# A change to a kernel

A Trainium2 kernel in raw Bass. Each change is traced through the code before it is run; then its result is given, and at the end why.

## The inputs

From the reference program:

~~~python
D_MODEL = 2048
BATCH = 1
SEQ = 256
DEPTH = 2
GRID_W = 64
CTX_LEN = 256
N_MIXERS = 2
N_HEADS = 16
N_KV_HEADS = 4
HEAD_DIM = D_MODEL // N_HEADS
KV_GROUP = N_HEADS // N_KV_HEADS
KV_DIM = N_KV_HEADS * HEAD_DIM
QKV_DIM = D_MODEL + 2 * KV_DIM
ROPE_THETA = 10000.0
Q_BLOCK = 128
N_FOURIER_GROUPS = 8
FOURIER_GROUP_DIM = D_MODEL // N_FOURIER_GROUPS
D_FF = 4 * D_MODEL
N_MOD = 6
EPS = 1e-6
N_ATTN_LAYERS = (DEPTH + N_MIXERS - 1) // N_MIXERS
N_FOURIER_LAYERS = DEPTH // N_MIXERS
kernel_name = "hybrid_gqa_fourier_dit_block"
_drawn_inputs = setup_inputs
def setup_inputs(seed: int = 0) -> dict:
    key = jax.random.key(seed)
    ks = jax.random.split(key, 16)
    f32 = jnp.float32
    def normal(k, shape, std):
        return jax.random.normal(k, shape, f32) * std
    return {
        "x": normal(ks[0], (BATCH, SEQ, D_MODEL), 1.0),
        "c": normal(ks[1], (BATCH, D_MODEL), 1.0),
        "ctx": normal(ks[2], (BATCH, CTX_LEN, D_MODEL), 1.0),
        "c_ctx": normal(ks[3], (D_MODEL,), 1.0),
        "ada_w": normal(ks[4], (DEPTH, D_MODEL, N_MOD * D_MODEL), 0.02),
        "ada_b": normal(ks[5], (DEPTH, N_MOD * D_MODEL), 0.05),
        "norm_mix_g": 1.0 + normal(ks[6], (DEPTH, D_MODEL), 0.02),
        "norm_mlp_g": 1.0 + normal(ks[7], (DEPTH, D_MODEL), 0.02),
        "attn_w_qkv": normal(ks[8], (N_ATTN_LAYERS, D_MODEL, QKV_DIM), D_MODEL ** -0.5),
        "attn_q_norm_g": 1.0 + normal(ks[9], (N_ATTN_LAYERS, HEAD_DIM), 0.02),
        "attn_k_norm_g": 1.0 + normal(ks[10], (N_ATTN_LAYERS, HEAD_DIM), 0.02),
        "attn_w_o": normal(ks[11], (N_ATTN_LAYERS, D_MODEL, D_MODEL), D_MODEL ** -0.5),
        "fourier_w_o": normal(ks[12], (N_FOURIER_LAYERS, D_MODEL, D_MODEL), D_MODEL ** -0.5),
        "mlp_w1": normal(ks[13], (DEPTH, D_MODEL, D_FF), D_MODEL ** -0.5),
        "mlp_w2": normal(ks[14], (DEPTH, D_FF, D_MODEL), D_FF ** -0.5),
        "final_norm_g": 1.0 + normal(ks[15], (D_MODEL,), 0.02),
    }
def setup_inputs(seed=0):
    import zlib
    import numpy as np
    out = dict(_drawn_inputs(seed))
    spreads = {}
    factors = {'norm_mix_g': 8.0,
     'norm_mlp_g': 2.786,
     'attn_q_norm_g': 8.0,
     'attn_k_norm_g': 8.0,
     'final_norm_g': 2.774}
    for name, (base, spread) in spreads.items():
        noise = np.random.default_rng([zlib.crc32(name.encode()), seed]).standard_normal(out[name].shape)
        drawn = base * np.exp(spread * noise) if base else spread * noise
        out[name] = __import__('jax').numpy.asarray(drawn.astype(out[name].dtype))
    for name, factor in factors.items():
        out[name] = (out[name] * factor).astype(out[name].dtype)
    return out
~~~

## The kernel

This version passes the check below. Parts that the changes do not touch are left out, as marked.

~~~python
from contextlib import ExitStack
import numpy as np
import concourse.bass as bass
from concourse import mybir
F32 = mybir.dt.float32
F32R = mybir.dt.float32r
ALU = mybir.AluOpType
ACT = mybir.ActivationFunctionType
AX_X = mybir.AxisListType.X
P = 128
D = 2048
KT = D // P
T = 256
HEADS, KV_HEADS, HD = 16, 4, 128
D_FF = 8192
FT = D_FF // P
GRID_W = 64
EPS = 1e-6
ROOT_D = float(D) ** 0.5
ROOT_HD = float(HD) ** 0.5
SCALE = float(HD) ** -0.5
NC = 1024
RAW = 3
SPLIT = 4
LOOKAHEAD = 4
START = 2 * KT
P_KV = START
P_Q = P_KV + 8
P_WO = (P_Q + 16, P_Q + 160)
P_UP = (P_WO[0] + 16, P_WO[1] + 16)
P_DOWN = (P_UP[0] + 64, P_UP[1] + 64)
N_PIECES = P_DOWN[1] + 64
LAST_SLICE = 2 * N_PIECES
SUMS = [(0, 2), (0, 3), (0, 4), (1, 0), (1, 1), (0, 5), (1, 3), (1, 2), (1, 4), (1, 5)]
ROWS = {0: 0, 5: 1, 7: 2, 9: 3}
COLS = {1: 0, 2: 1, 3: 2, 4: 3, 6: 4, 8: 5}
UP_STEPS = {0: (4, 5, 6), 1: (9,)}
def step_slices(l):
    if l == 0:
        return {(0, 44, 85)[j] + (12 * t) // 5: (v, t) for j, v in enumerate(UP_STEPS[0]) for t in range(KT)}
    return {6 * t: (9, t) for t in range(KT)}
def turns(l):
    return {42: 4, 82: 5, 122: 6} if l == 0 else {106: 9}
V_C, V_CC, V_MIX, V_MLP, V_FIN, V_QG, V_KG = 0, 16, 32, 64, 96, 112, 113
N_MISC = 114
def layer_block(nc, x, c, ctx_in, c_ctx, ada_w, ada_b, norm_mix_g, norm_mlp_g, w_qkv, q_g, k_g, w_o,
# ... lines 47 to 49 left out
    def place(name, shape, dt, at):
        return nc.alloc_sbuf_tensor_at(name, shape, dt, offset=at)
    def sb(name, shape, dt=F32):
        at = base[0]
        base[0] += (int(np.prod(shape[1:])) * 4 + 31) // 32 * 32
        return place(name, shape, dt, at)
# ... lines 56 to 64 left out
    w_lo = sb("w_lo", [P, SPLIT, NC], F32R)
    ada_raw = sb("ada_raw", [P, 2, D])
    base_ada_sum = base[0]
    ada_sum = sb("ada_sum", [P, D])
    g_row = sb("g_row", [P, D])
    ident = sb("ident", [P, P])
    ones = sb("ones", [P, P])
# ... lines 72 to 74 left out
    misc = sb("misc", [P, N_MISC])
    silu = sb("silu", [P, KT, 2])
    sig = sb("sig", [P, 32])
    start_sum = sb("start_sum", [P, 2 * KT, 2])
# ... lines 79 to 112 left out
    junk = place("junk", [P, 2, 512], F32, shared + 4096)
    late_row = place("late_row", [P, D], F32, shared + 8192)
    y_rows = place("y_rows", [P, 2, D], F32, shared + 16384)
    hT = place("hT", [P, 4, 2, T], F32, shared + 36864)
    xn = place("xn", [P, 2, D], F32, shared + 49152)
    ps = stack.enter_context(nc.psum_tensor("ps", [P, 8, 512], F32))
    def sem(name):
        return stack.enter_context(nc.semaphore(name))
    raw_in = [sem(f"raw_in{i}") for i in range(RAW)]
    ada_in = [sem(f"ada_in{i}") for i in range(2)]
    small_in = sem("small_in")
    x_in = sem("x_in")
    ctx_rows_in = sem("ctx_rows_in")
    dft_in_sem = sem("dft_in_sem")
    ones_set = sem("ones_set")
    silu4_zero = sem("silu4_zero")
    silu4_ready = sem("silu4_ready")
    start_out = sem("start_out")
    start_T = sem("start_T")
    col_T = sem("col_T")
    row_T = sem("row_T")
    row_ready = sem("row_ready")
    bias_in = sem("bias_in")
    biased = sem("biased")
    hi_ready = sem("hi_ready")
    lo_ready = sem("lo_ready")
    slice_done = sem("slice_done")
    ada_used = sem("ada_used")
    mod_ready = sem("mod_ready")
    vec_T = sem("vec_T")
    vec_ready = sem("vec_ready")
    sig_ready = sem("sig_ready")
    silu_ready = sem("silu_ready")
    start_mods = sem("start_mods")
    a_ready = sem("a_ready")
    rows_T = sem("rows_T")
    rows_out = sem("rows_out")
    sq_ready = sem("sq_ready")
    sq_used = sem("sq_used")
    rms_ready = sem("rms_ready")
    eps_set = sem("eps_set")
    hrms_ready = sem("hrms_ready")
    t_ready = sem("t_ready")
    mod_done = sem("mod_done")
    hhi_ready = sem("hhi_ready")
    h_ready = sem("h_ready")
    k_out = sem("k_out")
    v_out = sem("v_out")
    q_out = sem("q_out")
    hsq_ready = sem("hsq_ready")
    hss_ready = sem("hss_ready")
    dve_step = sem("dve_step")
    hnorm_ready = sem("hnorm_ready")
    hswap_ready = sem("hswap_ready")
    head_ready = sem("head_ready")
# ... lines 168 to 208 left out
    w2_v = [w2[l].rearrange("(k p) (h n) -> k p h n", p=P, h=2) for l in range(2)]
    ada_v = [ada_w[l].rearrange("(t p) (m n) -> m t p n", p=P, n=D) for l in range(2)]
    block = stack.enter_context(nc.Block())
    @block.sync
    def _(sp):
        def load_piece(piece, src):
            if piece >= RAW:
                sp.wait_ge(lo_ready, 2 * (piece - RAW) + 2)
            sp.dma_start(raw[:, piece % RAW, :, :], src).then_inc(raw_in[piece % RAW], 16)
        for n in range(START):
            load_piece(n, ada_v[0][n // KT, n % KT].rearrange("p (k n) -> p k n", k=2))
        for q in range(8):
            load_piece(P_KV + q, wqkv_v[q, :, :, D:D + NC])
        for b in range(2):
            for q in range(8):
                load_piece(P_Q + 8 * b + q, wqkv_v[q, :, :, b * NC:(b + 1) * NC])
        for l in range(2):
            for k in range(KT):
                load_piece(P_WO[l] + k, wo_v[l][k])
            for b in range(16):
                for q in range(4):
                    sp_dst = raw[:, (P_UP[l] + 4 * b + q) % RAW, :, :].rearrange("p h (k n) -> p (h k) n", k=2)
                    sp.wait_ge(lo_ready, 2 * (P_UP[l] + 4 * b + q - RAW) + 2)
                    sp.dma_start(sp_dst, w1_v[l][b, q]).then_inc(raw_in[(P_UP[l] + 4 * b + q) % RAW], 16)
            for k in range(FT):
                load_piece(P_DOWN[l] + k, w2_v[l][k])
        sp.wait_ge(out_done, 16 * 8)
    @block.gpsimd
    def _(pool):
        def load_ada(n, src):
            if n >= 2:
                pool.wait_ge(ada_used, n - 1)
            pool.dma_start(ada_raw[:, n % 2, :], src).then_inc(ada_in[n % 2], 16)
        nc.gpsimd.memset(tick[:, 0:2], 0.0).then_inc(ticked, 1)
        for i, (lay, m) in enumerate(SUMS):
            for t in range(KT):
                load_ada(16 * i + t, ada_v[lay][m, t])
    @block.scalar
    def _(act):
        def split_hi(s):
            piece = s // 2
            act.wait_ge(raw_in[piece % RAW], 16 * (piece // RAW + 1))
            if s >= SPLIT:
                act.wait_ge(slice_done, s - SPLIT + 1)
            act.activation(w_hi[:, s % SPLIT, :], raw[:, piece % RAW, s % 2, :], ACT.Copy).then_inc(hi_ready, 1)
        def split_block(first, hook=None, pieces=8):
            for p in range(pieces):
                if hook:
                    hook(p)
                for s in (first + 2 * p + LOOKAHEAD, first + 2 * p + 1 + LOOKAHEAD):
                    split_hi(s)
        def square_pair(n, i, src):
            if 8 * n + i >= 2:
                act.wait_ge(sq_used, 8 * n + i - 1)
            act.activation(sq[:, i % 2], src[:, 2 * i:2 * i + 2, :], ACT.Square).then_inc(sq_ready, 1)
        def root(n, bank, slot):
            act.wait_ge(sq_used, 8 * n + 8)
            act.activation(rms[:, slot, :], ps[:, bank, 0:T], ACT.Sqrt, bias=eps_col[:, 0:1]).then_inc(rms_ready, 1)
        act.dma_start(vec_rows[0:96, 0, :], ada_b[0].rearrange("(t p) -> t p", p=P)).then_inc(small_in, 16)
        act.dma_start(vec_rows[0:96, 1, :], ada_b[1].rearrange("(t p) -> t p", p=P)).then_inc(small_in, 16)
        for r, n, v in ((V_C, 16, c[0]), (V_CC, 16, c_ctx), (V_FIN, 16, final_g), (V_QG, 1, q_g[0]), (V_KG, 1, k_g[0])):
            act.dma_start(vec_rows[r:r + n, 2, :], v.rearrange("(t p) -> t p", p=P)).then_inc(small_in, 16)
        act.dma_start(vec_rows[V_MIX:V_MIX + 32, 2, :], norm_mix_g.rearrange("l (t p) -> (l t) p", p=P)).then_inc(small_in, 16)
        act.dma_start(vec_rows[V_MLP:V_MLP + 32, 2, :], norm_mlp_g.rearrange("l (t p) -> (l t) p", p=P)).then_inc(small_in, 16)
        act.dma_start(ident[:, :], ident_in).then_inc(small_in, 16)
        act.dma_start(swap[:, :], swap_in).then_inc(small_in, 16)
        act.dma_start(g_row[0:1, :], ada_b[0:1, 2 * D:3 * D]).then_inc(bias_in, 16)
        act.dma_start(rope[:, :, :], rope_in.rearrange("a p t -> p a t")).then_inc(small_in, 16)
        act.dma_start(x_tm[:, :, :], x[0].rearrange("(a p) d -> p a d", p=P)).then_inc(x_in, 16)
# ... lines 278 to 282 left out
        act.wait_ge(silu4_zero, 1)
        act.activation(silu4[:, :, 0:4:2], silu[:, :, :], ACT.Copy).then_inc(silu4_ready, 1)
        def start_rows_out(m):
            act.wait_ge(slice_done, 32 * (m + 1))
            act.activation(start_rows[:, m * D:(m + 1) * D], ps[0:4, 4:8, :].rearrange("p b n -> p (b n)"),
                           ACT.Copy).then_inc(start_out, 1)
        def start_hook(n):
            if n == 16:
                act.wait_ge(rows_T, 16)
                start_rows_out(0)
            if n >= 16:
                st = (n - 16) // 8
                if n % 8 == 0:
                    act.wait_ge(rows_out, 8 * st + 8)
                square_pair(st, n % 8, (xT, ctxT)[st])
        for s in range(LOOKAHEAD):
            split_hi(s)
        split_block(0, start_hook, pieces=START)
        start_rows_out(1)
        root(0, 2, 0)
        root(1, 3, 1)
        def both(i):
            for n, dst, shift in ((0, h_hi, mod_col), (1, hc_hi, modc_col)):
                c0 = 2 * i + n
                act.wait_ge(t_ready, c0 + 1)
                for k in range(2):
                    kt = 2 * i + k
                    act.activation(tn[:, n, k], tn[:, n, k], ACT.Identity, bias=shift[:, kt:kt + 1],
                                   scale=a_col[:, n, kt:kt + 1]).then_inc(mod_done, 1)
                act.wait_ge(mod_done, 2 * (c0 + 1))
                act.activation(dst[:, 2 * i:2 * i + 2, :], tn[:, n], ACT.Copy).then_inc(hhi_ready, 1)
        act.wait_ge(a_ready, 2)
        both(0)
        split_block(2 * P_KV, lambda p: both(p + 1) if p < 7 else None)
        act.wait_ge(slice_done, 2 * P_Q)
        for g in range(KV_HEADS):
            act.activation(kT[:, g, :], ps[:, g, :], ACT.Copy).then_inc(k_out, 1)
        def row_out(i, blocks, bank0):
            for b in blocks:
                act.wait_ge(row_T, 4 * ROWS[i] + b + 1)
                act.activation(g_row[:, 512 * b:512 * (b + 1)], ps[:, bank0 + b, :], ACT.Copy).then_inc(row_ready, 1)
        row_out(0, range(4), 4)
        def head_src(r):
            return kT[:, r, :] if r < 4 else qT[:, 2 * (r - 4):2 * (r - 4) + 2, :].rearrange("p a t -> p (a t)")
        def head_square(r):
            if r < 4:
                act.wait_ge(k_out, 4)
            else:
                act.wait_ge(q_out, 4 if r < 8 else 8)
            if r >= 2:
                act.wait_ge(hss_ready, r - 1)
            act.activation(hsq[:, r % 2, :], head_src(r), ACT.Square).then_inc(hsq_ready, 1)
        def head_root(r, bank):
            act.wait_ge(hss_ready, r + 1)
            if r:
                act.wait_ge(hnorm_ready, r)
            act.activation(hrms[:, :], ps[:, bank, :], ACT.Sqrt, bias=eps_col[:, 1:2]).then_inc(hrms_ready, 1)
        def head_hook(r0, bank):
            return lambda p: head_square(r0 + p // 2) if p % 2 == 0 else head_root(r0 + p // 2, bank)
        split_block(2 * P_Q, head_hook(0, 5))
        for b in range(2):
            act.wait_ge(slice_done, 2 * P_Q + 16 * (b + 1))
            for i in range(4):
                act.activation(qT[:, 8 * b + 2 * i:8 * b + 2 * i + 2, :].rearrange("p a t -> p (a t)"),
                               ps[:, 4 * b + i, :], ACT.Copy).then_inc(q_out, 1)
            if b == 0:
                split_block(2 * P_Q + 16, head_hook(4, 1))
        for n in range(37):
            if n < 32:
# ... lines 352 to 372 left out
        def square_bank(q, j):
            act.wait_ge(x_blk, 8 * q + j + 1)
            if 8 * q + j >= 2:
                act.wait_ge(sq_done, 8 * q + j - 1)
            act.activation(junk[:, j % 2, :], x_tm[:, j // 4, 512 * (j % 4):512 * (j % 4 + 1)], ACT.Square,
                           accum_out=ss[:, j:j + 1]).then_inc(sq_done, 1)
        def root_of(q, tt):
            act.wait_ge(ss_ready, 2 * q + tt + 1)
            act.activation(rstd[:, tt, 1:2], rstd[:, tt, 0:1], ACT.Sqrt, bias=eps_col[:, 2:3],
                           scale=1.0 / D).then_inc(root_ready, 1)
        def modulate(q, i, bank, shift, gained):
            act.wait_ge(xT_ready, 8 * q + i + 1)
            if i == 0:
                act.wait_ge(a_ready, gained)
            if 8 * q + i >= 4:
                act.wait_ge(hl_ready, 8 * q + i - 3)
            for k in range(2):
                kt = 2 * i + k
                act.activation(hT[:, i % 4, k, :], ps[:, bank, k * T:(k + 1) * T], ACT.Identity, bias=shift[:, kt:kt + 1],
                               scale=a_col[:, q + 2, kt:kt + 1]).then_inc(hT_ready, 1)
        def stage_end(q, next_first):
            for j in range(4):
                square_bank(q, j)
            root_of(q, 0)
            square_bank(q, 4)
            square_bank(q, 5)
            if next_first:
                split_hi(next_first)
            square_bank(q, 6)
            square_bank(q, 7)
            root_of(q, 1)
        for l in range(2):
# ... lines 405 to 444 left out
            def b_half(blk):
                bank0 = 4 * (blk % 2)
                rows = u[:, 4 * blk:4 * blk + 4, :]
                act.wait_ge(slice_done, 2 * P_UP[l] + 8 * (blk + 1))
                act.activation(rows, ps[:, bank0:bank0 + 4, T:2 * T], ACT.Copy).then_inc(b_out, 1)
            def relu_square(blk):
                rows = u[:, 4 * blk:4 * blk + 4, :]
                act.wait_ge(ab_ready, 16 * l + blk + 1)
                act.activation(rows, rows, ACT.Relu).then_inc(relu_ready, 1)
                act.wait_ge(relu_ready, 16 * l + blk + 1)
                act.activation(rows, rows, ACT.Square).then_inc(u_ready, 1)
            for s in range(128):
# ... lines 457 to 465 left out
                if l == 0 and s == 46:
                    act.dma_start(g_row[0:1, :], ada_b[0:1, 5 * D:6 * D]).then_inc(bias_in, 16)
                if l == 1 and s == 8:
                    act.dma_start(g_row[0:1, :], ada_b[1:2, 5 * D:6 * D]).then_inc(bias_in, 16)
                if s in turns(l) and turns(l)[s] in ROWS:
                    row_out(turns(l)[s], range(4), 4 * ((blk + 1) % 2))
            first = 2 * P_DOWN[l]
            def u_hi(i):
                if i < 8:
                    act.wait_ge(slice_done, first - 8 + i + 1)
                else:
                    act.wait_ge(slice_done, first + 4 * (i - 8) + 4)
                slot = 2 * (i % 8)
                act.activation(h_hi[:, slot:slot + 2, :], u[:, 2 * i:2 * i + 2, :], ACT.Copy).then_inc(uhi_ready, 1)
# ... lines 480 to 486 left out
            relu_square(15)
            split_hi(first + 3)
            for s in range(124):
                if s % 4 == 0 and s // 4 + 3 < 32:
                    if s // 4 + 3 == 30:
                        act.wait_ge(u_ready, 16 * l + 16)
                    u_hi(s // 4 + 3)
                split_hi(first + s + LOOKAHEAD)
                if l == 0 and s == 80:
                    act.wait_ge(ulo_ready, 8)
                    act.dma_start(late_row[0:1, :], ada_b[1:2, 2 * D:3 * D]).then_inc(bias_in, 16)
                if l == 1 and s == 80:
                    act.wait_ge(ulo_ready, 32 + 8)
                    act.dma_start(late_row[:, :], final_g.partition_broadcast(P)).then_inc(fin_in, 16)
            stage_end(2 * l + 1, 2 * P_WO[1] if l == 0 else None)
        for tt in range(2):
            for b in range(4):
                act.wait_ge(fin_out, 4 * tt + b + 1)
                act.dma_start(out[0, tt * P:(tt + 1) * P, 512 * b:512 * (b + 1)],
                              y_rows[:, tt, 512 * b:512 * (b + 1)]).then_inc(out_done, 16)
    @block.vector
    def _(dve):
        def split_lo(s):
            dve.wait_ge(hi_ready, s + 1)
            nc.vector.tensor_tensor(w_lo[:, s % SPLIT, :], raw[:, s // 2 % RAW, s % 2, :],
                                    w_hi[:, s % SPLIT, :].bitcast(F32), ALU.subtract).then_inc(lo_ready, 1)
        def ada_step(v, t):
            n = KT * v + t
            dve.wait_ge(ada_in[n % 2], 16 * (n // 2 + 1))
            if t == 0 and v - 1 in ROWS:
                dve.wait_ge(row_T, 4 * ROWS[v - 1] + 4)
            if n > 0:
                dve.wait_ge(ada_used, n)
            col = silu[:, t, 0:1]
            if t == 0:
                ins = nc.vector.tensor_scalar(ada_sum[:, :], ada_raw[:, n % 2, :], col, None, ALU.mult)
            else:
                ins = nc.vector.scalar_tensor_tensor(ada_sum[:, :], ada_raw[:, n % 2, :], col, ada_sum[:, :],
                                                     ALU.mult, ALU.add)
            ins.then_inc(ada_used, 1)
        def add_bias(v, row):
            dve.wait_ge(ada_used, KT * v + KT)
            dve.wait_ge(bias_in, 16 * (ROWS[v] + 1))
            nc.vector.tensor_tensor(ada_sum[0:1, :], ada_sum[0:1, :], row[0:1, :], ALU.add).then_inc(biased, 1)
        def take_col(v, bank):
            lay, m = SUMS[v]
            col = 96 * lay + 16 * m
            dve.wait_ge(col_T, COLS[v] + 1)
            nc.vector.tensor_tensor(mod_col[:, col:col + 16], ps[:, bank, 0:16], bias_col[:, col:col + 16],
                                    ALU.add).then_inc(mod_ready, 1)
        def gain(n, g0, scale_cols, wait):
            dve.wait_ge(*wait)
            nc.vector.scalar_tensor_tensor(a_col[:, n, :], scale_cols, 1.0, misc[:, g0:g0 + KT], ALU.add,
                                           ALU.mult).then_inc(dve_step, 1)
            steps[0] += 1
            dve.wait_ge(dve_step, steps[0])
            nc.vector.tensor_scalar(a_col[:, n, :], a_col[:, n, :], ROOT_D, None, ALU.mult).then_inc(a_ready, 1)
        def gain_tm(q, g0, col, v):
            dve.wait_ge(mod_ready, COLS[v] + 1)
            nc.vector.scalar_tensor_tensor(a_col[:, q + 2, :], mod_col[:, col:col + 16], 1.0, misc[:, g0:g0 + KT], ALU.add,
                                           ALU.mult).then_inc(a_ready, 1)
        steps = [0]
        lowered = {}
        def step(ins):
            ins.then_inc(dve_step, 1)
            steps[0] += 1
            dve.wait_ge(dve_step, steps[0])
        def invert_rms(n, slot):
            dve.wait_ge(rms_ready, n + 1)
            step(nc.vector.reciprocal(rms[:, slot, :], rms[:, slot, :]))
        def normalise(i, src, slot, r):
            if slot in lowered:
                dve.wait_ge(h_ready, lowered[slot])
            nc.vector.tensor_tensor(tn[:, slot], src[:, 2 * i:2 * i + 2, :],
                                    rms[:, r:r + 1, :].to_broadcast([P, 2, T]), ALU.mult).then_inc(t_ready, 1)
        def lower(c0, i, slot, hi, lo):
            lowered[slot] = c0 + 1
            dve.wait_ge(hhi_ready, c0 + 1)
            nc.vector.tensor_tensor(lo[:, 2 * i:2 * i + 2, :], tn[:, slot],
                                    hi[:, 2 * i:2 * i + 2, :].bitcast(F32), ALU.subtract).then_inc(h_ready, 1)
        def split_block(first, hook=None, ada=None, pieces=8):
            for p in range(pieces):
                if hook:
                    hook(p)
                if ada:
                    ada(p)
                for s in (first + 2 * p + LOOKAHEAD, first + 2 * p + 1 + LOOKAHEAD):
                    split_lo(s)
# ... lines 575 to 578 left out
        nc.vector.memset(eps_col[:, 2:3], EPS).then_inc(eps_set, 1)
        for i, (dst, w) in enumerate(((bias_col[:, 0:96], 96), (bias_col[:, 96:192], 96), (misc[:, :], N_MISC))):
            dve.wait_ge(vec_T, 3)
            nc.vector.tensor_copy(dst, ps[:, 0, i * P:i * P + w]).then_inc(vec_ready, 1)
        dve.wait_ge(sig_ready, 1)
        nc.vector.tensor_tensor(silu[:, :, :], misc[:, 0:32].rearrange("p (a t) -> p t a", a=2),
                                sig[:, :].rearrange("p (a t) -> p t a", a=2), ALU.mult).then_inc(silu_ready, 1)
        dve.wait_ge(silu4_ready, 1)
        nc.vector.tensor_tensor(silu4[:, :, 1:4:2], silu[:, :, :], silu4[:, :, 0:4:2].bitcast(F32),
                                ALU.subtract).then_inc(silu4_ready, 1)
        def start_hook(n):
            if 2 <= n < 18:
                v = n - 2
                dst = (xT if v < 8 else ctxT)[:, 2 * (v % 8):2 * (v % 8) + 2, :]
                dve.wait_ge(rows_T, v + 1)
                nc.vector.tensor_copy(dst, ps[:, v % 2, :].rearrange("p (a t) -> p a t", a=2)).then_inc(rows_out, 1)
        for s in range(LOOKAHEAD):
            split_lo(s)
        split_block(0, start_hook, pieces=START)
        invert_rms(0, 0)
        invert_rms(1, 1)
        dve.wait_ge(start_T, 1)
        step(nc.vector.tensor_reduce(start_sum[:, :, :].rearrange("p f a -> p (f a)"),
                                     ps[:, 0, 0:P].rearrange("p (f h) -> p f h", h=2), AX_X, ALU.add))
        nc.vector.tensor_tensor(mod_col[:, 0:32], start_sum[:, :, 0], bias_col[:, 0:32], ALU.add).then_inc(start_mods, 1)
        nc.vector.tensor_tensor(modc_col[:, :], start_sum[:, :, 1], bias_col[:, 0:32], ALU.add).then_inc(start_mods, 1)
        gain(0, V_MIX, mod_col[:, 16:32], (start_mods, 2))
        gain(1, V_MIX, modc_col[:, 16:32], (start_mods, 2))
        def norm_both(i):
            for n, src in ((0, xT), (1, ctxT)):
                normalise(i, src, n, n)
        def lower_both(i):
            for n, hi, lo in ((0, h_hi, h_lo), (1, hc_hi, hc_lo)):
                lower(2 * i + n, i, n, hi, lo)
        norm_both(0)
        lower_both(0)
        def kv_hook(p):
            if p < 7:
                norm_both(p + 1)
                lower_both(p + 1)
        def kv_ada(p):
            for t in (2 * p, 2 * p + 1):
                ada_step(0, t)
        split_block(2 * P_KV, kv_hook, kv_ada)
        dve.wait_ge(slice_done, 2 * P_Q)
        for st in range(4):
            nc.vector.tensor_copy(vS[:, st, :], ps[:, 4 + st, :]).then_inc(v_out, 1)
        add_bias(0, g_row)
        step(nc.vector.tensor_scalar(misc[:, V_QG:V_KG + 1], misc[:, V_QG:V_KG + 1], ROOT_HD, None, ALU.mult))
        def head_src(r):
            return kT[:, r, :] if r < 4 else qT[:, 2 * (r - 4):2 * (r - 4) + 2, :].rearrange("p a t -> p (a t)")
        def head_norm(r):
            dve.wait_ge(hrms_ready, r + 1)
            step(nc.vector.reciprocal(hrms[:, :], hrms[:, :]))
            g = V_KG if r < 4 else V_QG
            nc.vector.scalar_tensor_tensor(head_src(r), head_src(r), misc[:, g:g + 1], hrms[:, :], ALU.mult,
                                           ALU.mult).then_inc(hnorm_ready, 1)
        def head_rope(r, bank):
            heads = 1 if r < 4 else 2
            dve.wait_ge(hswap_ready, r + 1)
            dst = head_src(r)[:, 0:heads * T].rearrange("p (a t) -> p a t", a=heads)
            sw = ps[:, bank, 0:heads * T].rearrange("p (a t) -> p a t", a=heads)
            rot = hrot[:, 0:heads * T].rearrange("p (a t) -> p a t", a=heads)
            cos = rope[:, 0:1, :].to_broadcast([P, heads, T])
            sin = rope[:, 1:2, :].to_broadcast([P, heads, T])
            if r:
                dve.wait_ge(head_ready, r)
            step(nc.vector.tensor_tensor(rot, sw, sin, ALU.mult))
            step(nc.vector.tensor_tensor(dst, dst, cos, ALU.mult))
            nc.vector.tensor_tensor(dst, dst, rot, ALU.add).then_inc(head_ready, 1)
        def head_hook(r0, bank):
            def hook(p):
                if p % 2 == 1:
                    if p > 1:
                        head_rope(r0 + p // 2 - 1, bank + 1)
                    head_norm(r0 + p // 2)
            return hook
        for b in range(2):
            split_block(2 * P_Q + 16 * b, head_hook(4 * b, 5 if b == 0 else 1),
                        lambda p: ada_step(1, 8 * b + p))
            head_rope(4 * b + 3, 6 if b == 0 else 2)
        take_col(1, 0)
        for n in range(37):
            if n < 32 and n % 2 == 0:
                ada_step(2, n // 2)
            if n < 32:
                dve.wait_ge(score_ready, n + 1)
                step(nc.vector.tensor_reduce(nmax[:, n, 0:1], ps[:, n % 3, :], AX_X, ALU.max))
                nc.vector.tensor_scalar(nmax[:, n, 1:2], nmax[:, n, 0:1], -SCALE, None, ALU.mult).then_inc(max_ready, 1)
            m = n - 1
            if 0 <= m < 32:
                dve.wait_ge(exp_ready, m + 1)
                step(nc.vector.reciprocal(nmax[:, m, 3:4], nmax[:, m, 2:3]))
                nc.vector.tensor_scalar(prob[:, m % 3, :], prob[:, m % 3, :], nmax[:, m, 3:4], None,
                                        ALU.mult).then_inc(prob_ready, 1)
            if n % 3 == 2 and n <= 11:
                head_norm(8 + n // 3)
            if n % 3 == 1 and 4 <= n <= 13:
                head_rope(8 + n // 3 - 1, 7)
            if n >= 5 and n % 2 == 1:
                h = (n - 5) // 2
                dve.wait_ge(o_hi_ready, h + 1)
                nc.vector.tensor_tensor(h_lo[:, h, :], ps[:, 5 + h % 2, 0:T], h_hi[:, h, :].bitcast(F32),
                                        ALU.subtract).then_inc(o_ready, 1)
        take_col(2, 0)
        def gate_bank(q, j):
            tt, nb = j // 4, j % 4
            cols = slice(512 * nb, 512 * (nb + 1))
            if j < 7:
                dve.wait_ge(bank_full, 7 * q + j + 1)
            else:
                dve.wait_ge(slice_done, 2 * P_WO[q // 2] + 32 if q % 2 == 0 else 2 * P_DOWN[q // 2] + 128)
            if j == 0:
                dve.wait_ge(row_ready, 4 * q + 4)
            nc.vector.tensor_tensor(gated[:, j % 2, :], ps[:, 4 * (1 - tt) + nb, :], g_row[:, cols], ALU.mult).then_inc(gated_ready, 1)
            dve.wait_ge(gated_ready, 8 * q + j + 1)
            nc.vector.tensor_tensor(x_tm[:, tt, cols], x_tm[:, tt, cols], gated[:, j % 2, :], ALU.add).then_inc(x_blk, 1)
        def total(q, tt):
            dve.wait_ge(sq_done, 8 * q + 4 * tt + 4)
            nc.vector.tensor_reduce(rstd[:, tt, 0:1], ss[:, 4 * tt:4 * tt + 4], AX_X, ALU.add).then_inc(ss_ready, 1)
        def invert(q, tt):
            dve.wait_ge(root_ready, 2 * q + tt + 1)
            step(nc.vector.reciprocal(rstd[:, tt, 1:2], rstd[:, tt, 1:2]))
        def normed(q, tt, b):
            cols = slice(512 * b, 512 * (b + 1))
            nc.vector.tensor_scalar(xn[:, tt, cols], x_tm[:, tt, cols], rstd[:, tt, 1:2], None, ALU.mult).then_inc(xn_ready, 1)
        def h_split(q, i):
            c0 = 8 * q + i
            dve.wait_ge(hT_ready, 2 * c0 + 2)
            nc.vector.tensor_copy(h_hi[:, 2 * i:2 * i + 2, :], hT[:, i % 4]).then_inc(h16_ready, 1)
            dve.wait_ge(h16_ready, c0 + 1)
            nc.vector.tensor_tensor(h_lo[:, 2 * i:2 * i + 2, :], hT[:, i % 4], h_hi[:, 2 * i:2 * i + 2, :].bitcast(F32),
                                    ALU.subtract).then_inc(hl_ready, 1)
        def stage_end(q, next_first, middle=None):
            for j in range(5):
                gate_bank(q, j)
            total(q, 0)
            gate_bank(q, 5)
            if next_first:
                split_lo(next_first)
            invert(q, 0)
            gate_bank(q, 6)
            gate_bank(q, 7)
            if middle:
                middle()
            for b in range(4):
                if q < 3:
                    normed(q, 0, b)
            total(q, 1)
            invert(q, 1)
            for b in range(4):
                if q < 3:
                    normed(q, 1, b)
        for l in range(2):
            if l == 1:
                split_lo(2 * P_WO[1] + 1)
                dve.wait_ge(dft_hi_ready, 1)
                nc.vector.tensor_tensor(dft_lo[:, :, :], dft[:, :, :], dft_hi[:, :, :].bitcast(F32),
                                        ALU.subtract).then_inc(dft_ready, 1)
                h_split(1, 0)
                h_split(1, 1)
                for g in range(9):
                    if g < 8:
                        for nt in range(2):
                            dve.wait_ge(zhi_ready, 2 * g + nt + 1)
                            nc.vector.tensor_tensor(z_lo[:, g % 2, nt, :], ps[:, 2 * (g % 2) + nt, :],
                                                    z_hi[:, g % 2, nt, :].bitcast(F32), ALU.subtract).then_inc(z_ready, 1)
                    if g + 2 < 8:
                        h_split(1, g + 2)
                    if g >= 1:
                        dve.wait_ge(yhi_ready, g)
                        nc.vector.scalar_tensor_tensor(h_lo[:, 2 * g - 2:2 * g, :],
                                                       ps[:, 4 + (g - 1) % 2, :].rearrange("p (a t) -> p a t", a=2), 1.0 / T,
                                                       h_hi[:, 2 * g - 2:2 * g, :].bitcast(F32),
                                                       ALU.mult, ALU.subtract).then_inc(y_ready, 1)
                split_lo(2 * P_WO[1] + 2)
                split_lo(2 * P_WO[1] + 3)
            first = 2 * P_WO[l]
            v = 3 if l == 0 else 8
            for s in range(28):
                if s % 2 == 0:
                    ada_step(v, s // 2)
                split_lo(first + s + LOOKAHEAD)
            ada_step(v, 14)
            ada_step(v, 15)
            q = 2 * l
            def scales():
                take_col(v, 7)
                if l == 0:
                    gain_tm(0, V_MLP, 64, 2)
                else:
                    gain_tm(2, V_MLP + KT, 160, 8)
            stage_end(q, 2 * P_UP[l], scales)
            first = 2 * P_UP[l]
            split_lo(first + 1)
            h_split(q, 0)
            split_lo(first + 2)
            h_split(q, 1)
            split_lo(first + 3)
            h_split(q, 2)
            def add_halves(blk):
                bank0 = 4 * (blk % 2)
                rows = u[:, 4 * blk:4 * blk + 4, :]
                dve.wait_ge(b_out, 16 * l + blk + 1)
                nc.vector.tensor_tensor(rows, ps[:, bank0:bank0 + 4, 0:T], rows, ALU.add).then_inc(ab_ready, 1)
            sums = step_slices(l)
            for s in range(128):
                blk, p = s // 8, s % 8
                if blk == 0 and p < 5:
                    h_split(q, p + 3)
                if blk and p == 0:
                    add_halves(blk - 1)
                if s < 124:
                    split_lo(first + s + LOOKAHEAD)
                if s in sums:
                    ada_step(*sums[s])
                    if sums[s][0] in ROWS and sums[s][1] == KT - 1:
                        add_bias(sums[s][0], g_row)
                if s in turns(l) and turns(l)[s] in COLS:
                    take_col(turns(l)[s], 4 * ((blk + 1) % 2))
                    if turns(l)[s] == 4:
                        gain_tm(1, V_MIX + KT, 112, 4)
            first = 2 * P_DOWN[l]
            def u_lo(i):
                slot = 2 * (i % 8)
                dve.wait_ge(uhi_ready, 32 * l + i + 1)
                nc.vector.tensor_tensor(h_lo[:, slot:slot + 2, :], u[:, 2 * i:2 * i + 2, :],
                                        h_hi[:, slot:slot + 2, :].bitcast(F32), ALU.subtract).then_inc(ulo_ready, 1)
            for i in range(3):
                u_lo(i)
            split_lo(first)
            split_lo(first + 1)
            add_halves(15)
            split_lo(first + 2)
            split_lo(first + 3)
            for s in range(124):
                if s % 4 == 0 and s // 4 + 3 < 32:
                    u_lo(s // 4 + 3)
                split_lo(first + s + LOOKAHEAD)
                if l == 0 and s % 7 == 2 and s // 7 < KT:
                    ada_step(7, s // 7)
                    if s // 7 == KT - 1:
                        add_bias(7, late_row)
            stage_end(2 * l + 1, 2 * P_WO[1] if l == 0 else None)
        dve.wait_ge(fin_in, 16)
        for tt in range(2):
            for b in range(4):
                cols = slice(512 * b, 512 * (b + 1))
                nc.vector.scalar_tensor_tensor(y_rows[:, tt, cols], x_tm[:, tt, cols], rstd[:, tt, 1:2], late_row[:, cols],
                                               ALU.mult, ALU.mult).then_inc(fin_out, 1)
    @block.tensor
    def _(pe):
        mm = nc.tensor.matmul
        def three(dst, w_h, w_l, m_h, m_l, start, stop):
            mm(dst, w_h, m_h, start=start, stop=False, skip_group_check=True)
            mm(dst, w_h, m_l, start=False, stop=False, skip_group_check=True)
            return mm(dst, w_l, m_h, start=False, stop=stop, skip_group_check=True)
        def tile_out(bank0, j):
            return ps[:, bank0 + j // 2, (j % 2) * T:(j % 2 + 1) * T]
        def project_slice(s, bank0, rows, first, last):
            pe.wait_ge(lo_ready, s + 1)
            for j in range(8):
                w = slice(j * P, (j + 1) * P)
                ins = three(tile_out(bank0, j), w_hi[:, s % SPLIT, w], w_lo[:, s % SPLIT, w], h_hi[:, rows, :],
                            h_lo[:, rows, :], first and j % 2 == 0, last)
            ins.then_inc(slice_done, 1)
        def turn_col(v, bank):
            pe.wait_ge(ada_used, KT * (v + 1))
            for f in range(KT):
                ins = mm(ps[:, bank, f:f + 1], ada_sum[:, f * P:(f + 1) * P], ones[:, 0:1], start=True, stop=True)
            ins.then_inc(col_T, 1)
        def turn_row(v, blocks, bank0):
            pe.wait_ge(biased, ROWS[v] + 1)
            for b in blocks:
                mm(ps[:, bank0 + b, :], ones[:, :], ada_sum[:, 512 * b:512 * (b + 1)], start=True, stop=True).then_inc(row_T, 1)
        def bank_of(tt, nb):
            return ps[:, 4 * (1 - tt) + nb, :]
        def rows_bank(s, k, tt, nb, start, stop, frees=0):
            tok, cols = slice(tt * P, (tt + 1) * P), slice(512 * (nb % 2), 512 * (nb % 2 + 1))
            ins = mm(bank_of(tt, nb), h_hi[:, k % KT, tok], w_hi[:, s % SPLIT, cols], start=start, stop=False)
            if frees:
                ins.then_inc(slice_done, frees)
            mm(bank_of(tt, nb), h_hi[:, k % KT, tok], w_lo[:, s % SPLIT, cols], start=False, stop=False)
            return mm(bank_of(tt, nb), h_lo[:, k % KT, tok], w_hi[:, s % SPLIT, cols], start=False, stop=stop)
        def rows_slice(first, k, half):
            s = first + 2 * k + half
            pe.wait_ge(lo_ready, s + 1)
            for tt in range(2):
                for nb in (2 * half, 2 * half + 1):
                    ins = rows_bank(s, k, tt, nb, k == 0, False)
            ins.then_inc(slice_done, 1)
        def rows_last(first, k0):
            pe.wait_ge(lo_ready, first + 2 * k0 + 4)
            for tt in range(2):
                for nb in range(4):
                    rows_bank(first + 2 * k0 + nb // 2, k0, tt, nb, False, False, 1 if tt == 1 and nb == 2 else 0)
                    ins = rows_bank(first + 2 * k0 + 2 + nb // 2, k0 + 1, tt, nb, False, True, 2 if tt == 1 and nb == 3 else 0)
                    if tt == 0 or nb < 3:
                        ins.then_inc(bank_full, 1)
            ins.then_inc(slice_done, 1)
        def turn_x(q, tt, i, bank, wait_bank=None):
            pe.wait_ge(xn_ready, 8 * min(q, 2) + 4 * tt + i // 2 + 1)
            for k in range(2):
                f = 2 * i + k
                ins = nc.tensor.transpose(ps[:, bank, k * T + tt * P:k * T + (tt + 1) * P], xn[:, tt, f * P:(f + 1) * P], ident[:, :])
            if tt == 1:
                ins.then_inc(xT_ready, 1)
        def up_slice(l, blk, p):
            s = 2 * P_UP[l] + 8 * blk + p
            pe.wait_ge(lo_ready, s + 1)
            for a in range(2):
                k = 2 * p + a
                for j in range(4):
# ... lines 892 to 895 left out
                    ins = mm(ps[:, bank, 0:T], w_lo[:, s % SPLIT, w], h_hi[:, k, :], start=False, stop=(k == KT - 1),
                             skip_group_check=True)
            ins.then_inc(slice_done, 1)
        def sum_pair(n, bank, i):
            pe.wait_ge(sq_ready, 8 * n + i + 1)
            for k in range(2):
                ins = mm(ps[:, bank, 0:T], ones[:, :], sq[:, i % 2, k, :], start=(i == 0 and k == 0), stop=(i == 7 and k == 1))
            ins.then_inc(sq_used, 1)
        pe.wait_ge(small_in, 16 * 12)
        for i, n in enumerate((96, 96, N_MISC)):
            nc.tensor.transpose(ps[:, 0, i * P:i * P + n], vec_rows[0:n, i, :], ident[0:n, 0:n]).then_inc(vec_T, 1)
        def turn_rows(v):
# ... lines 908 to 920 left out
            ins.then_inc(rows_T, 1)
        pe.wait_ge(silu4_ready, 2)
        pe.wait_ge(ones_set, 1)
        for n in range(START):
            m, t = n // KT, n % KT
            if n == KT:
                pe.wait_ge(start_out, 1)
            for k in range(2):
                s = 2 * n + k
                pe.wait_ge(lo_ready, s + 1)
                for h in range(2):
                    bank, cols = 4 + 2 * k + h, slice(512 * h, 512 * (h + 1))
                    mm(ps[:, bank, :], silu4[:, t, :], w_hi[:, s % SPLIT, cols], start=(t == 0), stop=False)
                    ins = mm(ps[:, bank, :], silu4[:, t, :], w_lo[:, s % SPLIT, cols], start=False, stop=(t == KT - 1))
                ins.then_inc(slice_done, 1)
            if n < 16:
                turn_rows(n)
# ... lines 938 to 943 left out
        for s in range(16):
            if s % 2 == 0:
                pe.wait_ge(h_ready, s + 2)
            pe.wait_ge(lo_ready, 2 * P_KV + s + 1)
            for j in range(4):
                w = slice(j * P, (j + 1) * P)
                for st, (sh, sl) in enumerate(((h_hi, h_lo), (hc_hi, hc_lo))):
                    three(ps[:, j, st * T:(st + 1) * T], w_hi[:, s % SPLIT, w], w_lo[:, s % SPLIT, w], sh[:, s, :], sl[:, s, :],
                          s == 0 and st == 0, s == 15)
            for st in range(4):
                sh, sl = (h_hi, h_lo) if st < 2 else (hc_hi, hc_lo)
                tok = slice((st % 2) * P, (st % 2 + 1) * P)
                ins = three(ps[:, 4 + st, :], sh[:, s, tok], sl[:, s, tok], w_hi[:, s % SPLIT, 512:1024],
                            w_lo[:, s % SPLIT, 512:1024], s == 0, s == 15)
            ins.then_inc(slice_done, 1)
        pe.wait_ge(v_out, 4)
        turn_row(0, range(4), 4)
        def head_ss(r, bank):
            pe.wait_ge(hsq_ready, r + 1)
            if r >= 1:
                pe.wait_ge(hrms_ready, r)
            if r >= 9:
                pe.wait_ge(head_ready, r)
            mm(ps[:, bank, :], ones[:, :], hsq[:, r % 2, :], start=True, stop=True).then_inc(hss_ready, 1)
        def head_swap(r, bank):
            pe.wait_ge(hnorm_ready, r + 1)
            if r >= 1:
                pe.wait_ge(head_ready, r)
            src = kT[:, r, :] if r < 4 else qT[:, 2 * (r - 4):2 * (r - 4) + 2, :].rearrange("p a t -> p (a t)")
            mm(ps[:, bank, :], swap[:, :], src, start=True, stop=True).then_inc(hswap_ready, 1)
        for b in range(2):
            for s in range(16):
# ... lines 976 to 985 left out
                if s % 4 == 0 and s:
                    head_swap(4 * b + s // 4 - 1, 6 if b == 0 else 2)
                project_slice(2 * P_Q + 16 * b + s, 4 * b, s, s == 0, s == 15)
            head_swap(4 * b + 3, 6 if b == 0 else 2)
        pe.wait_ge(head_ready, 8)
# ... lines 991 to 1026 left out
        for l in range(2):
            q = 2 * l
            if l == 1:
                def stage1(g):
                    pe.wait_ge(hl_ready, 8 + g + 1)
                    if g >= 2:
                        pe.wait_ge(z_ready, 2 * g - 2)
                    for nt in range(2):
                        tok = slice(nt * P, (nt + 1) * P)
                        for k in range(2):
                            ins = three(ps[:, 2 * (g % 2) + nt, :], h_hi[:, 2 * g + k, tok], h_lo[:, 2 * g + k, tok],
                                        dft_hi[:, k, 0:2 * T], dft_lo[:, k, 0:2 * T], k == 0, k == 1)
                        ins.then_inc(z_mm, 1)
                def stage2(g):
                    pe.wait_ge(z_ready, 2 * g + 2)
                    if g == 0:
                        pe.wait_ge(row_ready, 4 * ROWS[7] + 2)
                    if g >= 2:
                        pe.wait_ge(y_ready, g - 1)
# ... lines 1046 to 1054 left out
                def turn_pair(i):
                    if i >= 2:
                        pe.wait_ge(hT_ready, 2 * (8 + i - 2) + 2)
                    for tt in range(2):
                        turn_x(1, tt, i, 6 + i % 2)
# ... lines 1060 to 1078 left out
            else:
                pe.wait_ge(z_ready, 16)
                pe.wait_ge(y_ready, 8)
                pe.wait_ge(row_ready, 4 * ROWS[7] + 4)
            for k in range(KT - 2):
                for half in range(2):
                    rows_slice(first, k, half)
            rows_last(first, KT - 2)
            def turn_pair(i):
                if i >= 4:
                    pe.wait_ge(hT_ready, 2 * (8 * q + i - 4) + 2)
                for tt in range(2):
                    turn_x(q, tt, i, 4 + i % 4)
# ... lines 1092 to 1094 left out
            for i in range(3):
                turn_pair(i)
            pe.wait_ge(mod_ready, COLS[v] + 1)
            turn_pair(3)
            pe.wait_ge(x_blk, 8 * q + 8)
            for blk in range(16):
# ... lines 1101 to 1104 left out
                for p in range(8):
# ... lines 1106 to 1110 left out
                    t = turns(l).get(8 * blk + p)
                    if t is not None:
                        pe.wait_ge(ab_ready, 16 * l + blk)
                        if t in ROWS:
                            turn_row(t, range(4), 4 * ((blk + 1) % 2))
                            pe.wait_ge(row_ready, 4 * ROWS[t] + 4)
                        else:
                            turn_col(t, 4 * ((blk + 1) % 2))
                            pe.wait_ge(mod_ready, COLS[t] + 1)
            first = 2 * P_DOWN[l]
            for k in range(FT - 2):
# ... lines 1122 to 1130 left out
def constants():
# ... lines 1132 to 1138 left out
    tok = np.arange(T)
    row, col = (tok // GRID_W).astype(np.float32), (tok % GRID_W).astype(np.float32)
    ang = np.concatenate([row[:, None] * inv, col[:, None] * inv], axis=1)
    ang = np.repeat(ang.T, 2, axis=0).astype(np.float64)
    rope = np.stack([np.cos(ang), np.sin(ang)]).astype(np.float32)
# ... lines 1144 to 1147 left out
_INS = ["x", "c", "ctx", "c_ctx", "ada_w", "ada_b", "norm_mix_g", "norm_mlp_g", "attn_w_qkv", "attn_q_norm_g",
        "attn_k_norm_g", "attn_w_o", "fourier_w_o", "mlp_w1", "mlp_w2", "final_norm_g"]
def kernel(**inputs):
# ... lines 1151 to 1156 left out
    for name in _INS:
        a = _np.ascontiguousarray(inputs[name])
        arrays[f"in_{name}"] = a
        args.append(nc.dram_tensor(f"in_{name}", a.shape, _mybir.dt.from_np(a.dtype), kind="ExternalInput").ap())
    for name, a in zip(("ident", "swap", "rope", "dft"), constants()):
        arrays[f"const_{name}"] = a
        args.append(nc.dram_tensor(f"const_{name}", a.shape, _mybir.dt.from_np(a.dtype), kind="ExternalInput").ap())
    args.append(nc.dram_tensor("out_0", (1, T, D), _mybir.dt.float32, kind="ExternalOutput").ap())
# ... lines 1165 to 1168 left out
~~~

## The check

Each version is built for the chip and then run in the instruction-level simulator with its race detector on. The run must end, and the outputs must be finite and agree with the reference within bounds. A version can fail by a data race, a semaphore race, a deadlock, NaN or inf, wrong values, a read of memory that it has not written, or a refusal by the build. The simulator fills memory that was never written with NaN and refuses most reads of bytes that still belong to an earlier tile.

## Change 1, to the kernel above

~~~diff
--- before.py
+++ after.py
@@ -240,9 +240,30 @@
                 pool.wait_ge(ada_used, n - 1)
             pool.dma_start(ada_raw[:, n % 2, :], src).then_inc(ada_in[n % 2], 16)
         nc.gpsimd.memset(tick[:, 0:2], 0.0).then_inc(ticked, 1)
-        for i, (lay, m) in enumerate(SUMS):
-            for t in range(KT):
-                load_ada(16 * i + t, ada_v[lay][m, t])
+        def ada_step(v, t):
+            n = KT * v + t
+            pool.wait_ge(ada_in[n % 2], 16 * (n // 2 + 1))
+            if t == 0 and v - 1 in ROWS:
+                pool.wait_ge(row_T, 4 * ROWS[v - 1] + 4)
+            if t == 0 and v - 1 in COLS:
+                pool.wait_ge(col_T, COLS[v - 1] + 1)
+            if n > 0:
+                pool.wait_ge(ada_used, n)
+            else:
+                pool.wait_ge(silu4_ready, 2)
+            col = silu[:, t, 0:1]
+            if t == 0:
+                ins = nc.gpsimd.tensor_scalar(ada_sum[:, :], ada_raw[:, n % 2, :], col, None, ALU.mult)
+            else:
+                ins = nc.gpsimd.scalar_tensor_tensor(ada_sum[:, :], ada_raw[:, n % 2, :], col, ada_sum[:, :],
+                                                     ALU.mult, ALU.add)
+            ins.then_inc(ada_used, 1)
+        order = [(lay, m, t) for lay, m in SUMS for t in range(KT)]
+        for n, (lay, m, t) in enumerate(order):
+            load_ada(n, ada_v[lay][m, t])
+            if n >= 1:
+                ada_step((n - 1) // KT, (n - 1) % KT)
+        ada_step(9, KT - 1)
     @block.scalar
     def _(act):
         def split_hi(s):
@@ -510,20 +531,6 @@
             dve.wait_ge(hi_ready, s + 1)
             nc.vector.tensor_tensor(w_lo[:, s % SPLIT, :], raw[:, s // 2 % RAW, s % 2, :],
                                     w_hi[:, s % SPLIT, :].bitcast(F32), ALU.subtract).then_inc(lo_ready, 1)
-        def ada_step(v, t):
-            n = KT * v + t
-            dve.wait_ge(ada_in[n % 2], 16 * (n // 2 + 1))
-            if t == 0 and v - 1 in ROWS:
-                dve.wait_ge(row_T, 4 * ROWS[v - 1] + 4)
-            if n > 0:
-                dve.wait_ge(ada_used, n)
-            col = silu[:, t, 0:1]
-            if t == 0:
-                ins = nc.vector.tensor_scalar(ada_sum[:, :], ada_raw[:, n % 2, :], col, None, ALU.mult)
-            else:
-                ins = nc.vector.scalar_tensor_tensor(ada_sum[:, :], ada_raw[:, n % 2, :], col, ada_sum[:, :],
-                                                     ALU.mult, ALU.add)
-            ins.then_inc(ada_used, 1)
         def add_bias(v, row):
             dve.wait_ge(ada_used, KT * v + KT)
             dve.wait_ge(bias_in, 16 * (ROWS[v] + 1))
@@ -616,10 +623,7 @@
             if p < 7:
                 norm_both(p + 1)
                 lower_both(p + 1)
-        def kv_ada(p):
-            for t in (2 * p, 2 * p + 1):
-                ada_step(0, t)
-        split_block(2 * P_KV, kv_hook, kv_ada)
+        split_block(2 * P_KV, kv_hook)
         dve.wait_ge(slice_done, 2 * P_Q)
         for st in range(4):
             nc.vector.tensor_copy(vS[:, st, :], ps[:, 4 + st, :]).then_inc(v_out, 1)
@@ -654,13 +658,10 @@
                     head_norm(r0 + p // 2)
             return hook
         for b in range(2):
-            split_block(2 * P_Q + 16 * b, head_hook(4 * b, 5 if b == 0 else 1),
-                        lambda p: ada_step(1, 8 * b + p))
+            split_block(2 * P_Q + 16 * b, head_hook(4 * b, 5 if b == 0 else 1))
             head_rope(4 * b + 3, 6 if b == 0 else 2)
         take_col(1, 0)
         for n in range(37):
-            if n < 32 and n % 2 == 0:
-                ada_step(2, n // 2)
             if n < 32:
                 dve.wait_ge(score_ready, n + 1)
                 step(nc.vector.tensor_reduce(nmax[:, n, 0:1], ps[:, n % 3, :], AX_X, ALU.max))
@@ -756,11 +757,7 @@
             first = 2 * P_WO[l]
             v = 3 if l == 0 else 8
             for s in range(28):
-                if s % 2 == 0:
-                    ada_step(v, s // 2)
                 split_lo(first + s + LOOKAHEAD)
-            ada_step(v, 14)
-            ada_step(v, 15)
             q = 2 * l
             def scales():
                 take_col(v, 7)
@@ -790,10 +787,8 @@
                     add_halves(blk - 1)
                 if s < 124:
                     split_lo(first + s + LOOKAHEAD)
-                if s in sums:
-                    ada_step(*sums[s])
-                    if sums[s][0] in ROWS and sums[s][1] == KT - 1:
-                        add_bias(sums[s][0], g_row)
+                if s in sums and sums[s][0] in ROWS and sums[s][1] == KT - 1:
+                    add_bias(sums[s][0], g_row)
                 if s in turns(l) and turns(l)[s] in COLS:
                     take_col(turns(l)[s], 4 * ((blk + 1) % 2))
                     if turns(l)[s] == 4:
@@ -815,10 +810,8 @@
                 if s % 4 == 0 and s // 4 + 3 < 32:
                     u_lo(s // 4 + 3)
                 split_lo(first + s + LOOKAHEAD)
-                if l == 0 and s % 7 == 2 and s // 7 < KT:
-                    ada_step(7, s // 7)
-                    if s // 7 == KT - 1:
-                        add_bias(7, late_row)
+                if l == 0 and s == 7 * KT:
+                    add_bias(7, late_row)
             stage_end(2 * l + 1, 2 * P_WO[1] if l == 0 else None)
         dve.wait_ge(fin_in, 16)
         for tt in range(2):
~~~

### Trace

1. Hunks in order.
 - Pool: the bare loading loop becomes a loop of `load_ada(n)` followed by `ada_step(n-1)`. It touches `ada_raw` (2 slots), `ada_sum`, `silu`, `ada_in`, `ada_used`, `row_T`, `col_T` and `silu4_ready`.
 - Vector: `ada_step` is deleted.
 - Vector: `kv_ada` (v=0) is removed.
 - Vector: the v=1 lambda and the v=2 calls in the attention loop are removed.
 - Vector: the v=3 and v=8 calls in the WO loop are removed.
 - Vector: in the UP loop only `add_bias` at the last step of a row sum remains.
 - Vector: in the DOWN loop v=7 steps go, and `add_bias(7, late_row)` moves from s=107 to s=112.

2. Loop order on Pool: can it lock itself? `load_ada(n)` waits `ada_used >= n-1` for n >= 2, while steps 0..n-2 are already issued.
 - n=0: load. n=1: load, then step 0, which waits `ada_in[0] >= 16` and `silu4_ready >= 2`.
 - n=2: load waits `ada_used >= 1`, made by step 0. Step 1 waits `ada_in[1] >= 16` and `ada_used >= 1`.
 - n=80: load waits 79, step 79 waits `ada_in[1] >= 640`.
 - n=159: load waits 158, step 158, then `ada_step(9, 15)` with n=159 waits `ada_in[1] >= 1280`: 80 loads on the odd slot times 16.
 No self-cycle, and each slot has one DMA in flight, so each multiple of 16 can only be met by that DMA.

3. Does load n overwrite a slot being read? Load n writes slot n%2, last read by step n-2. `ada_used >= n-1` counts steps 0..n-2 complete. Closed by `pool.wait_ge(ada_used, n - 1)`.

4. Same-engine chain on `ada_sum`: step n reads what step n-1 wrote. The Trainium skill's GPSIMD page warns that consecutive Pool instructions are no barrier between cores; `pool.wait_ge(ada_used, n)` is a real completion wait. `ada_used` has one incrementing engine still.

5. Operands. All are F32 in SBUF: `ada_sum` [128,2048], `ada_raw[:, n%2, :]` [128,2048], `col` [128,1]. No PSUM operand, so the skill's ban on GpSimd PSUM access is respected. The forms `tensor_scalar` and `scalar_tensor_tensor` keep the argument order used on Vector. The Trainium skill does not say that GpSimd lacks them; some doubt about the build stays open.

6. Who writes `silu` before step 0? Vector multiplies `misc` by `sig` and increments `silu_ready`; ACT copies into `silu4` (increment 1); Vector waits `silu4_ready >= 1` and subtracts (increment 2). Value 2 therefore follows the write of `silu`. ACT's first increment alone cannot reach 2. Closed by `pool.wait_ge(silu4_ready, 2)`.

7. When a sum ends, can Pool overwrite `ada_sum` too early?
 - Rows 0, 5, 7, 9: `add_bias(v)` waits `ada_used >= 16v+16`, alters partition 0, increments `biased`; PE's `turn_row` reads four blocks and increments `row_T` four times. Step (v+1, 0) waits `4*ROWS[v]+4`: for v=0, 4; for v=5, 8; for v=7, 12. This covers both the bias write and the matmul reads.
 - Columns 1, 2, 3, 4, 6, 8: formerly Vector's own `take_col` stood between. Now `pool.wait_ge(col_T, COLS[v-1]+1)`: for v=2, 1; v=3, 2; v=4, 3; v=5, 4; v=7, 5; v=9, 6. `turn_col` increments on its last matmul, and the tensor page has matmuls finishing in order. Every predecessor 0..8 is in one of the two tables.

8. Cycles between Pool and the others? Vector's `add_bias(0, g_row)` waits `ada_used >= 16`; Pool's sum 0 needs only loads and `silu`. PE's turn of 1 needs sum 1, which needs `row_T >= 4`, given after `add_bias(0)`. Sum 2 needs `col_T >= 1`, before attention; sum 3 needs `col_T >= 2`, after it. Vector's WO `split_lo` no longer waits on sums. Sum 5 follows the turn of 4 at s=42; `add_bias(5)` comes at s = 44+36 = 80, before PE's turn at 82. Sum 6 follows that turn, taken at 122. Sum 7 follows it. `add_bias(7)` at s=112 is inside `range(124)`, and ACT issued the late row at s=80. Vector at s=112 has issued `split_lo` of s=116, while PE needs no `biased` count for 7 until layer 1. Sum 9's `add_bias` at s=90 precedes the turn at 106. No cycle.

9. Waits lost with the removed Vector steps: `row_T` waits on Vector disappear. What did they protect? `ada_sum` only, plus anything later on Vector that leaned on them. `g_row` is read by `gate_bank` behind `row_ready >= 4*q+4`. ACT overwrites `g_row` after `row_T`, hence after `add_bias` read it. `late_row` is read by Vector behind `bias_in >= 48`.

10. PSUM banks: `ada_used` now rises early, so does a turn write a bank still being read? `turn_row` still waits `biased` from Vector and, for 0, `v_out >= 4`. For `turn_col(1, 0)`, PE has `pe.wait_ge(head_ready, 8)`; heads 4..7 waited for `q_out`, so bank 0 was evacuated. In UP, `pe.wait_ge(ab_ready, 16 * l + blk)` guards the other half. The lines around `turn_col(2, 0)` and `turn_col(v, 7)` are left out.

11. Early first write of `ada_sum`: it moves from the KV phase to just after `silu4_ready`. The saved address `base_ada_sum` suggests some start-up buffer may share those bytes; the placements are left out. If one does and is live past `silu4_ready`, such as a buffer of the squares, Pool's write would race with it; `vec_rows`, read before `vec_T`, would be safe. Among printed lines no reader or writer is shown on those bytes before KV.

12. Weighing. Every visible handover of `ada_sum`, `ada_raw` and `silu` is waited for, including the added `col_T` wait. The riskiest new access is Pool's step (v,0) overwriting `ada_sum` after a column turn, closed by `pool.wait_ge(col_T, COLS[v - 1] + 1)`. The remaining doubts are the aliasing behind `base_ada_sum`, which would be a race, and acceptance of the Pool instruction forms by the build. On the printed lines the forecast is a pass, held with moderate confidence.

Verdict before the run: it passes the check (chance of passing: 54 in 100).

### Result

The version was refused by the build.

~~~text
ValueError: I-806: Engine Pool is invalid for TensorScalarPtr instruction. Must be DVE. A scalar_tensor_tensor runs only on the Vector engine (DVE), and the compiler refuses the program. Use nc.vector.scalar_tensor_tensor
  line 1158, in kernel: layer_block(nc, *args)
  line 236, in layer_block: @block.gpsimd
  line 265, in _: ada_step((n - 1) // KT, (n - 1) % KT)
  line 258, in ada_step: ins = nc.gpsimd.scalar_tensor_tensor(ada_sum[:, :], ada_raw[:, n % 2, :], col, ada_sum[:, :],
~~~

## Trying a fix

The message refuses `nc.gpsimd.scalar_tensor_tensor`: that form runs only on the Vector engine. Line 265 reaches it through `ada_step`. Step (0, 0) took the `tensor_scalar` branch and was accepted, so the refusal comes at (0, 1), the first call with `t` above 0. The change moved Vector's fused form to Pool unaltered. A repair that keeps the step on Pool can scale and add in two forms Pool accepts, with a completion wait between them; moving the step back would undo the change. The slot of `ada_raw` can hold the product, since load n+2 waits for step n. Step 11's doubt is mended too: bytes at `base_ada_sum` likely serve start-up, and the first sum formerly followed `rms_ready` and `start_T`. Pool's step 0 regains that order through `a_ready`.

~~~diff
--- before.py
+++ after.py
@@ -139,4 +139,5 @@
     slice_done = sem("slice_done")
     ada_used = sem("ada_used")
+    ada_scaled = sem("ada_scaled")
     mod_ready = sem("mod_ready")
     vec_T = sem("vec_T")
@@ -252,10 +253,13 @@
             else:
                 pool.wait_ge(silu4_ready, 2)
+                pool.wait_ge(a_ready, 2)
             col = silu[:, t, 0:1]
             if t == 0:
                 ins = nc.gpsimd.tensor_scalar(ada_sum[:, :], ada_raw[:, n % 2, :], col, None, ALU.mult)
             else:
-                ins = nc.gpsimd.scalar_tensor_tensor(ada_sum[:, :], ada_raw[:, n % 2, :], col, ada_sum[:, :],
-                                                     ALU.mult, ALU.add)
+                nc.gpsimd.tensor_scalar(ada_raw[:, n % 2, :], ada_raw[:, n % 2, :], col, None,
+                                        ALU.mult).then_inc(ada_scaled, 1)
+                pool.wait_ge(ada_scaled, (KT - 1) * v + t)
+                ins = nc.gpsimd.tensor_tensor(ada_sum[:, :], ada_raw[:, n % 2, :], ada_sum[:, :], ALU.add)
             ins.then_inc(ada_used, 1)
         order = [(lay, m, t) for lay, m in SUMS for t in range(KT)]
~~~

Both Pool forms should build: `tensor_scalar` was already accepted, and `tensor_tensor` is an ordinary Pool operation. `ada_scaled` rises 15 times per sum, so `(KT - 1) * v + t` counts exactly the product just made, and `ada_used` still rises only after the add has read the slot. Waiting for `a_ready >= 2` needs no modulation sum, so it closes no cycle. The risks left are an unprinted PSUM turn or alias that leaned on Vector's old order; they look small. Chance of passing: 80 in 100.

The patched version passed the check.

The run confirms that the product in `ada_raw`, the wait on `ada_scaled` and the add on Pool build and agree with the reference, so the patch cures the fault for the check; it was not run on a chip. All sums stay on Pool. `pool.wait_ge(a_ready, 2)` rests on a guess at left-out placements and was not tested alone. It gives up the overlap of the first sum with the start-up phase.

## Why change 1 failed

The deciding rule comes from the message: a `scalar_tensor_tensor` belongs to the Vector engine alone, whatever its operands and its two operations. In the kernel before the change the same expression was issued as `nc.vector.scalar_tensor_tensor`, so the choice of engine kept these lines legal. No wait or count of the change bears on the refusal.

On a chip. The build refuses this version, so no program exists and nothing reaches a chip.

The trace in hindsight. Step 5 went wrong. It weighed the forms by dtype, memory and argument order, and left their acceptance by engine as "some doubt"; step 12 then forecast a pass over that doubt. The printed sign was that each `scalar_tensor_tensor` in the printed lines of the passing kernel is on `nc.vector`, while Pool there issues only a `memset` and DMAs, so nothing showed Pool accepting it.

Step 11's suspicion, an early write of `ada_sum` over aliased start-up bytes, was not reached by any run of this version. The patched version moves that write behind `a_ready >= 2`, so its pass does not tell whether the early write would have raced.

The change removes Vector's `row_T` waits, as step 9 notes, and step 7's Pool waits carry over the protection of `ada_sum`. The patched version drops the same Vector waits and passes, so no fault shows there.

To carry over. When a change moves an instruction to another engine, here from Vector to Pool, check for each instruction form that the new engine accepts it, not only that its operands are in a memory the engine can reach; `scalar_tensor_tensor` runs only on Vector, while the patched version's `tensor_scalar` and `tensor_tensor` are accepted on Pool.
